# Moving the per-head query/key transposes of the retention mixer from TensorE to VectorE block transposes with a DRAM round trip

A Trainium2 kernel in raw Bass, reviewed for correctness before it was run.

## The reference

~~~python
import jax, jax.numpy as jnp
from jax import lax
import numpy as np
D_MODEL = 2048
BATCH = 1
SEQ = 256
DEPTH = 2
N_MIXERS = 2
FOX_HEADS = 16
FOX_HEAD_DIM = D_MODEL // FOX_HEADS
RET_HEADS = 8
RET_QK_DIM = D_MODEL // RET_HEADS
RET_V_DIM = 2 * RET_QK_DIM
D_FF = 4 * D_MODEL
Q_BLOCK = 128
RET_CHUNK = 128
RMS_EPS = 1e-6
ROPE_BASE = 10000.0
N_FOX = (DEPTH + 1) // 2
N_RET = DEPTH // 2
kernel_name = "fox_retnet_hybrid_trunk"
def rmsnorm(x, g):
    x32 = x.astype(jnp.float32)
    y = x32 * lax.rsqrt(jnp.mean(jnp.square(x32), axis=-1, keepdims=True) + RMS_EPS)
    return (y * g.astype(jnp.float32)).astype(x.dtype)
def fox_mixer(h, wq, wk, wv, wf, bf, wo):
    B, S, _ = h.shape
    H, dh = FOX_HEADS, FOX_HEAD_DIM
    def heads(w):
        return (h @ w).reshape(B, S, H, dh).transpose(0, 2, 1, 3).astype(jnp.float32)
    q = heads(wq) * (dh ** -0.5)
    k = heads(wk)
    v = heads(wv)
    log_f = jax.nn.log_sigmoid((h @ wf + bf).astype(jnp.float32))
    c = jnp.cumsum(log_f, axis=1).transpose(0, 2, 1)
    nb = S // Q_BLOCK
    q_blocks = q.reshape(B, H, nb, Q_BLOCK, dh).transpose(2, 0, 1, 3, 4)
    c_blocks = c.reshape(B, H, nb, Q_BLOCK).transpose(2, 0, 1, 3)
    k_pos = jnp.arange(S)
    def one_block(args):
        qi, ci, bi = args
        q_pos = bi * Q_BLOCK + jnp.arange(Q_BLOCK)
        logits = jnp.einsum('bhqd,bhkd->bhqk', qi, k) + ci[..., None] - c[:, :, None, :]
        logits = jnp.where(k_pos[None, :] <= q_pos[:, None], logits, -jnp.inf)
        p = jax.nn.softmax(logits, axis=-1)
        return jnp.einsum('bhqk,bhkd->bhqd', p, v)
    o = lax.map(one_block, (q_blocks, c_blocks, jnp.arange(nb)))
    o = o.transpose(1, 0, 3, 2, 4).reshape(B, S, H * dh)
    return o.astype(h.dtype) @ wo
def rotary(x, pos):
    half = x.shape[-1] // 2
    inv = ROPE_BASE ** (-jnp.arange(half, dtype=jnp.float32) / half)
    ang = pos[:, None] * inv[None, :]
    cos, sin = jnp.cos(ang), jnp.sin(ang)
    x1, x2 = x[..., :half], x[..., half:]
    return jnp.concatenate([x1 * cos - x2 * sin, x1 * sin + x2 * cos], axis=-1)
def retention_mixer(h, wq, wk, wv, wg, gn, wo):
    B, S, _ = h.shape
    H, dk, dv, C = RET_HEADS, RET_QK_DIM, RET_V_DIM, RET_CHUNK
    pos = jnp.arange(S, dtype=jnp.float32)
    q = (h @ wq).reshape(B, S, H, dk).transpose(0, 2, 1, 3).astype(jnp.float32)
    k = (h @ wk).reshape(B, S, H, dk).transpose(0, 2, 1, 3).astype(jnp.float32)
    v = (h @ wv).reshape(B, S, H, dv).transpose(0, 2, 1, 3).astype(jnp.float32)
    q = rotary(q, pos)
    k = rotary(k, pos) * (dk ** -0.5)
    log_gamma = jnp.log1p(-jnp.exp2(-5.0 - jnp.arange(H, dtype=jnp.float32)))
    idx = jnp.arange(C, dtype=jnp.float32)
    diff = idx[:, None] - idx[None, :]
    decay_in = jnp.where(diff >= 0,
                         jnp.exp(log_gamma[:, None, None] * jnp.maximum(diff, 0.0)), 0.0)
    q_decay = jnp.exp(log_gamma[:, None] * (idx + 1.0))[:, :, None]
    k_decay = jnp.exp(log_gamma[:, None] * (C - 1.0 - idx))[:, :, None]
    chunk_decay = jnp.exp(log_gamma * C)[:, None, None]
    nc = S // C
    qc = q.reshape(B, H, nc, C, dk).transpose(2, 0, 1, 3, 4)
    kc = k.reshape(B, H, nc, C, dk).transpose(2, 0, 1, 3, 4)
    vc = v.reshape(B, H, nc, C, dv).transpose(2, 0, 1, 3, 4)
    def step(state, xs):
        qi, ki, vi = xs
        inner = jnp.einsum('bhid,bhjd->bhij', qi, ki) * decay_in
        o = (jnp.einsum('bhij,bhje->bhie', inner, vi)
             + jnp.einsum('bhid,bhde->bhie', qi * q_decay, state))
        state = chunk_decay * state + jnp.einsum('bhjd,bhje->bhde', ki * k_decay, vi)
        return state, o
    state0 = jnp.zeros((B, H, dk, dv), jnp.float32)
    _, o = lax.scan(step, state0, (qc, kc, vc))
    o = o.transpose(1, 0, 3, 2, 4).reshape(B, S, H, dv)
    o = o * lax.rsqrt(jnp.mean(jnp.square(o), axis=-1, keepdims=True) + RMS_EPS)
    o = o.reshape(B, S, H * dv) * gn.astype(jnp.float32)
    gate = jax.nn.silu((h @ wg).astype(jnp.float32))
    return (gate * o).astype(h.dtype) @ wo
def sqrelu_mlp(h, w_up, w_down):
    return jnp.square(jax.nn.relu(h @ w_up)) @ w_down
def setup_inputs(seed: int = 0) -> dict:
    key = jax.random.key(seed)
    ks = jax.random.split(key, 24)
    D = D_MODEL
    def w(k, shape, fan_in):
        return jax.random.normal(k, shape, jnp.float32) * (fan_in ** -0.5)
    def gain(k, shape):
        return 1.0 + 0.05 * jax.random.normal(k, shape, jnp.float32)
    fd = FOX_HEADS * FOX_HEAD_DIM
    rk = RET_HEADS * RET_QK_DIM
    rv = RET_HEADS * RET_V_DIM
    return {
        "x": jax.random.normal(ks[0], (BATCH, SEQ, D), jnp.float32),
        "fox_norm": gain(ks[1], (N_FOX, D)),
        "fox_wq": w(ks[2], (N_FOX, D, fd), D),
        "fox_wk": w(ks[3], (N_FOX, D, fd), D),
        "fox_wv": w(ks[4], (N_FOX, D, fd), D),
        "fox_wf": w(ks[5], (N_FOX, D, FOX_HEADS), D),
        "fox_bf": jax.random.uniform(ks[6], (N_FOX, FOX_HEADS), jnp.float32, 1.0, 5.0),
        "fox_wo": w(ks[7], (N_FOX, fd, D), fd),
        "ret_norm": gain(ks[8], (N_RET, D)),
        "ret_wq": w(ks[9], (N_RET, D, rk), D),
        "ret_wk": w(ks[10], (N_RET, D, rk), D),
        "ret_wv": w(ks[11], (N_RET, D, rv), D),
        "ret_wg": w(ks[12], (N_RET, D, rv), D),
        "ret_gn": gain(ks[13], (N_RET, rv)),
        "ret_wo": w(ks[14], (N_RET, rv, D), rv),
        "mlp_norm": gain(ks[15], (DEPTH, D)),
        "mlp_up": w(ks[16], (DEPTH, D, D_FF), D),
        "mlp_down": w(ks[17], (DEPTH, D_FF, D), D_FF),
        "final_norm": gain(ks[18], (D,)),
    }
def reference(x, fox_norm, fox_wq, fox_wk, fox_wv, fox_wf, fox_bf, fox_wo,
              ret_norm, ret_wq, ret_wk, ret_wv, ret_wg, ret_gn, ret_wo,
              mlp_norm, mlp_up, mlp_down, final_norm):
    h = x
    for layer in range(DEPTH):
        j = layer // N_MIXERS
        if layer % N_MIXERS == 0:
            h = h + fox_mixer(rmsnorm(h, fox_norm[j]), fox_wq[j], fox_wk[j], fox_wv[j],
                              fox_wf[j], fox_bf[j], fox_wo[j])
        else:
            h = h + retention_mixer(rmsnorm(h, ret_norm[j]), ret_wq[j], ret_wk[j], ret_wv[j],
                                    ret_wg[j], ret_gn[j], ret_wo[j])
        h = h + sqrelu_mlp(rmsnorm(h, mlp_norm[layer]), mlp_up[layer], mlp_down[layer])
    return rmsnorm(h, final_norm)
_drawn_inputs = setup_inputs
def setup_inputs(seed=0):
    import zlib
    import numpy as np
    out = dict(_drawn_inputs(seed))
    spreads = {}
    factors = {'ret_gn': 3.155}
    for name, (base, spread) in spreads.items():
        noise = np.random.default_rng([zlib.crc32(name.encode()), seed]).standard_normal(out[name].shape)
        drawn = base * np.exp(spread * noise) if base else spread * noise
        out[name] = __import__('jax').numpy.asarray(drawn.astype(out[name].dtype))
    for name, factor in factors.items():
        out[name] = (out[name] * factor).astype(out[name].dtype)
    return out
~~~

## The kernel before

This version passed the check below.

Parts that the change does not touch are left out, as marked.

~~~python
from collections import namedtuple
from contextlib import ExitStack
import concourse.bass as bass
from concourse import mybir
from concourse.alu_op_type import AluOpType as ALU
F32 = mybir.dt.float32
F32R = mybir.dt.float32r
ACT = mybir.ActivationFunctionType
AX_X = mybir.AxisListType.X
P = 128
D = 2048
S = 256
TOKS = S // P
NB = 512
KT = D // P
PER_SLOT = 2
SLOTS = KT // PER_SLOT
SW = PER_SLOT * NB
RAW = 4
QUADS = D // NB
FOX_HEADS, FOX_DIM = 16, 128
HPG = NB // FOX_DIM
GROUPS = FOX_HEADS // HPG
RET_HEADS, RET_QK, RET_V = 8, 256, 512
RET_HALF = RET_HEADS // 2
D_FF = 8192
SUPER = D_FF // D
EPS = 1e-6
MASKED = -3e38
FOX_BLOCKS = GROUPS * 3 + QUADS
MLP_BLOCKS = SUPER * 2 * QUADS
RET_BLOCKS = 2 * (RET_HALF * 3 + QUADS)
WF_COLS = KT * 2 * FOX_HEADS
BLOCKS = FOX_BLOCKS + RET_BLOCKS + 2 * MLP_BLOCKS
PAIRS = MLP_BLOCKS // 2
RING = 6
RING_AT = SLOTS - RING
RING_FIRST = 0
RAW_MLP = 6
SEVEN = 7
KT_SEVEN = 4
REST = SLOTS - KT_SEVEN // PER_SLOT
B11, TAU1, TAU3, B21, TAU2, B22, TAU4 = range(SEVEN)
S1, S2, S3, S4 = range(4)
PLAIN_PAIR, SEVEN_PAIR, ONE_BLOCK = range(3)
TILES_OF = (2 * SLOTS, SEVEN + 2 * REST, SLOTS)
LOADS_OF = (2 * SLOTS, 2 * SLOTS, SLOTS)
HALF_UNITS = 2 * RET_HALF + QUADS // 2
RET_UNITS = 2 * HALF_UNITS
Unit = namedtuple("Unit", "kind block tiles loads pairs sevens ones sums first_bank")
def list_units():
    units, at = [], dict(block=FOX_BLOCKS, tiles=0, loads=0, pairs=0, sevens=0, ones=0)
    def add(kind, sums=0, first_bank="acc"):
        units.append(Unit(kind, sums=sums, first_bank=first_bank, **at))
        at["block"] += 1 if kind == ONE_BLOCK else 2
# ... lines 56 to 72 left out
UNITS = list_units()
MLP_TILES = UNITS[PAIRS].tiles
X_SUMS_OF_RET, A_SUMS_OF_RET, X_SUMS_OF_MLP = SUPER + 2, SUPER + 3, SUPER + 5
# ... lines 76 to 81 left out
LATE = {mlp_unit(m, i) for m in range(2) for i in range(2, PAIRS, 4)}
LATE_REST = 2
# ... lines 84 to 110 left out
ALL_TILES = [(u, t) for u, unit in enumerate(UNITS) for t in range(TILES_OF[unit.kind])]
# ... lines 112 to 121 left out
USED = count_used()
# ... lines 123 to 139 left out
PLACES = place_loads()
TB = 32
GRID = P // TB
OF_FOUR = QUADS - 1
RET_NORM_AT = SUPER * QUADS
MLP_NORM_AT = RET_NORM_AT + OF_FOUR
UPS_AT = (0, MLP_NORM_AT + OF_FOUR)
TURNS = UPS_AT[1] + SUPER * QUADS
def turn_of_pair(m, i):
    if i == 0:
        return MLP_NORM_AT + 2 if m else None
    if i == PAIRS - 1:
        return None if m else RET_NORM_AT
    return UPS_AT[m] + (i - 1) // 4 * QUADS + (i - 1) % 4 * 2 if (i - 1) % 4 < 2 else None
def list_staged():
    staged, of_turn = QUADS, []
    ups = SUPER * QUADS
    for quads, turns in ((ups, ups), (QUADS, OF_FOUR), (2 * RET_HEADS, 0), (QUADS, OF_FOUR), (ups, ups)):
        of_turn += [staged + q + 1 for q in range(turns)]
        staged += quads
    return of_turn
STAGED = list_staged()
C_ID, C_TRI, C_ONE, C_MASK = 0, P, 2 * P, 3 * P
C_COS = C_MASK + 3 * P
C_SIN = C_COS + TOKS * P
C_PICK = C_SIN + TOKS * P
C_END = C_PICK + HPG
XT_PIECES = ((0, 2), (2, 4), (4, 8), (8, 12), (12, 16))
WARM = 5
LO_ROW = 32
C_ROWS = LO_ROW + HPG
# ... lines 171 to 190 left out
def build_trunk(nc, x, x_t, w_stream, gains, gn, wf, bf, consts, decay, out):
    with ExitStack() as ctx:
        def sb(name, cols, dt=F32, parts=P):
            return ctx.enter_context(nc.sbuf_tensor(name, [parts, cols], dt))
        def sem(name):
            return ctx.enter_context(nc.semaphore(name))
# ... lines 197 to 252 left out
        ret_sums = cut(1024, 2 * NB)
        ret_parts = [gain[:, n * NB:(n + 1) * NB] for n in range(4)]
        v_hi, v_lo = ([part[:, (t + 1) * D - NB:(t + 1) * D] for t in range(TOKS)] for part in (aT_hi, aT_lo))
        gate_r = [cut(2048 + t * NB, NB) for t in range(TOKS)]
        inner = cut(3072, 384)
        inner_hi, inner_lo = wf_split[:, 0:3 * P], wf_split[:, 3 * P:6 * P]
        decay_t = cut(3456, 384)
        gn_t = cut(3840, RET_V)
        rot = cut(4352, 4 * S)
        y = raw
        mlp_parts = [cut(n * NB, NB) for n in range(4)]
        mlp_sums = cut(4 * NB, 2 * NB)
        more_raw = [cut(6 * NB + n * SW, SW) for n in range(RAW_MLP - RAW)]
        def mlp_raw(u, load):
            r = PLACES[u, load][0]
            return raw[:, r * SW:(r + 1) * SW] if r < RAW else more_raw[r - RAW]
        def mlp_slot(u, t):
            return RING_AT + (UNITS[u].tiles + t + RING_FIRST) % RING
        def s_cols(up):
            return slice(0, SW) if up else slice(SW, 2 * SW)
        def in_toks_and_tiles(part, quad):
            quads = part[:, :].rearrange("p (t d) -> p t d", t=TOKS)[:, :, quad * NB:(quad + 1) * NB]
            return quads.rearrange("p t (j a r) -> p t j a r", j=NB // P, a=GRID)
        fetched_tiles = evac_both[:, :].rearrange("p (a t j r) -> p t j a r", a=GRID, t=TOKS, j=NB // P)
        def bank(name):
            return ctx.enter_context(nc.psum_tensor(name, [P, NB], F32))
        acc = [bank(f"acc{t}") for t in range(TOKS)]
        tr_both = ctx.enter_context(nc.psum_tensor("tr", [P, TOKS * NB], F32))
# ... lines 281 to 283 left out
        def banks_of(u):
            return (*acc, *sc) if UNITS[u].first_bank == "acc" else (*sc, *acc)
        raw_in = [sem(f"raw_in{r}") for r in range(RAW)]
        hi_made = sem("hi_made")
        lo_made = sem("lo_made")
        w_used = sem("w_used")
        acc_done = pair("acc_done")
        acc_out = pair("acc_out")
        staged = pair("staged")
        tr_done = pair("tr_done")
        tr_hi = pair("tr_hi")
        tr_out = pair("tr_out")
        x_in = pair("x_in")
        xT_in = [sem(f"xT_in{n}") for n in range(len(XT_PIECES))]
        xT_hi_made, xT_made = sem("xT_hi_made"), sem("xT_made")
        half_in, half_hi, half_made = sem("half_in"), sem("half_hi"), sem("half_made")
        warm_set = sem("warm_set")
        gain_in = sem("gain_in")
        ident_in, const_in = sem("ident_in"), sem("const_in")
# ... lines 303 to 336 left out
        x_done, z_done, e_done, w_done = (sem(f"{n}_done") for n in ("x_bank", "z_bank", "e_bank", "w_bank"))
        x_out, z_out, e_out, w_out = (sem(f"{n}_out") for n in ("x_bank", "z_bank", "e_bank", "w_bank"))
        t1_out, p7_out = sem("t1_out"), sem("p7_out")
        u_made, v_made, g_made = sem("u_made"), sem("v_made"), sem("g_made")
        relu_made = sem("relu_made")
        folded = sem("folded")
        turned, parked, fetched = sem("turned"), sem("parked"), sem("fetched")
        turn_hi_made, turn_out = sem("turn_hi_made"), sem("turn_out")
        park = nc.dram_tensor("park", (TURNS, P, TOKS * NB), F32, kind="Internal").ap()
        block = ctx.enter_context(nc.Block())
        def wait(eng, s, value):
            if not (isinstance(value, int) and value <= 0):
                eng.wait_ge(s, value)
        def slot_cols(s, kk):
            return slice(s * SW + kk * NB, s * SW + (kk + 1) * NB)
        def tile_count(u, t):
            return UNITS[u].tiles + t + 1
        def wait_landed(eng, u, load):
            r, filled, _ = PLACES[u, load]
# ... lines 356 to 366 left out
        def wait_sum(eng, u, tau):
            eng.wait_ge(sum_made, 4 * UNITS[u].sevens + (TAU1, TAU3, TAU2, TAU4).index(tau) + 1)
        @block.sync
        def _(sp):
# ... lines 371 to 428 left out
                c = slice(n * NB, (n + 1) * NB)
                sp.dma_start(out[P:2 * P, c], y[:, D + n * NB:D + (n + 1) * NB]).then_inc(stored, 16)
            sp.wait_ge(stored, 16 * (1 + QUADS))
        @block.gpsimd
        def _(pool):
            pool.memset(wf_split[:, WF_COLS:].bitcast(F32), 0.0).then_inc(zeros_set, 1)
            pool.memset(log_f_group[:, :], 0.0).then_inc(zeros_set, 1)
            fox_staged = QUADS
            mlp_staged = SUPER * QUADS + QUADS
            ret_staged = RET_HEADS * 2 + QUADS
            last_use = [0, fox_staged, fox_staged + mlp_staged, fox_staged + mlp_staged + ret_staged]
            def load_gain(n):
                for t in range(TOKS):
                    wait(pool, staged[t], last_use[n])
                pool.dma_start(gain[:, :], gains[n]).then_inc(gain_in, 16)
            pool.wait_ge(lo_made, SLOTS)
            load_gain(0)
            load_gain(1)
            def turn(n):
                pool.wait_ge(turned, n + 1)
                pool.dma_start(park[n], stage_both[:, :]).then_inc(parked, 16)
                pool.wait_ge(parked, 16 * (n + 1))
                wait(pool, turn_out, n)
                rows = park[n].rearrange("(a c) (b k) -> b c a k", a=GRID, b=GRID)
                for g in range(GRID):
                    pool.dma_start(evac_both[g * TB:(g + 1) * TB, :].rearrange("p (a k) -> p a k", a=GRID),
                                   rows[g]).then_inc(fetched, 16)
            for n in range(MLP_NORM_AT):
                turn(n)
            pool.wait_ge(mlp_lo, MLP_TILES)
            def head(hd):
                wait(pool, inner_made, hd)
                wait(pool, gated[1], hd)
                pool.dma_start(decay_t, decay[hd]).then_inc(table_in, 16)
                pool.dma_start(gn_t, gn[hd]).then_inc(table_in, 16)
                pool.wait_ge(table_in, hd * 32 + 32)
                for t in range(TOKS):
                    pool.wait_ge(silu_made[t], hd + 1)
                    pool.tensor_tensor(gate_r[t], gate_r[t], gn_t, ALU.mult).then_inc(gated[t], 1)
            for hd in range(RET_HEADS):
                head(hd)
            load_gain(2)
            for n in range(MLP_NORM_AT, UPS_AT[1]):
                turn(n)
            for n in range(UPS_AT[1], TURNS):
# ... lines 474 to 476 left out
        def _(pe):
            T = Tally("block", "tr0", "tr1", "staged0", "staged1", "group", "ret_head")
            def product(lhs, tok, first, last, fresh=False, banks=acc):
                hi_t, lo_t = lhs
                for s in range(first, last):
                    if s == 0:
                        wait(pe, acc_out[tok], T("block"))
                        if fresh:
                            pe.wait_ge(tr_out[tok], T(f"tr{tok}"))
# ... lines 486 to 499 left out
            def batch(tok, by_act=False, blocks_ago=0):
                if by_act:
                    pe.wait_ge(acc_out[tok], T("block", 1 - blocks_ago))
                else:
                    T.up(f"staged{tok}")
                    pe.wait_ge(staged[tok], T(f"staged{tok}"))
                wait(pe, tr_out[tok], T(f"tr{tok}"))
                for j in range(NB // P):
                    m = pe.transpose(tr[tok][:, j * P:(j + 1) * P], stage[tok][:, j * P:(j + 1) * P], ident)
# ... lines 509 to 565 left out
            def cumulate():
# ... lines 567 to 574 left out
                pe.matmul(c[0:C_ROWS, 2 * P:3 * P], rows[0], ones, start=True, stop=False)
                pe.matmul(c[0:C_ROWS, 2 * P:3 * P], rows[1], tri, start=False, stop=True).then_inc(cum_done, 1)
            def scores(j):
                b = sc[j % 2]
# ... lines 579 to 587 left out
                pe.matmul(b[:, 0:P], q[:, 0:P], k[:, 0:P], start=False, stop=False)
                pe.matmul(b[:, P:3 * P], q[:, P:S], k[:, 0:S], start=False, stop=True).then_inc(score_done, 1)
            def transpose_probs(j):
                b = mix[j % 2]
# ... lines 592 to 597 left out
            def mix_values(tok, blocks_ago):
                pe.wait_ge(acc_out[tok], T("block", 1 - blocks_ago))
                pe.wait_ge(pT_out, T("group") * HPG)
                wait(pe, tr_out[tok], T(f"tr{tok}"))
                for j in range(HPG):
                    v_cols = slice(j * FOX_DIM, (j + 1) * FOX_DIM)
# ... lines 604 to 725 left out
            def seven_pair(u, lhs, between, turned=False, after_block=False, heads_done=0, end=False, first_turn=None,
# ... lines 727 to 733 left out
                pe.wait_ge(s_lo, unit.sums)
                wait(pe, v_made, unit.sevens)
                wait(pe, o_out, TOKS * heads_done)
                block_sum(u, TAU1, mix[1], lambda kk: s_part(up, S1, kk), True, True)
                pe.wait_ge(w_out if after_block else z_out, unit.pairs)
# ... lines 739 to 741 left out
                between(B21)
                wait(pe, u_made, unit.sevens)
                block_sum(u, TAU2, mix[0], lambda kk: s_part(up, S2, kk), True, True)
                between(TAU2)
# ... lines 746 to 790 left out
                seven_pair(mlp_unit(m, i), xT if i % 4 < 2 else aT, between, turned=was_normed,
                           heads_done=RET_HEADS * m, end=m == 1 and i == PAIRS - 1, first_turn=first_turn, turns=turns)
            plain_pair(mlp_unit(0, 0))
            for i in range(1, PAIRS):
                mlp_pair(0, i)
            skip_staged(OF_FOUR)
            def ret_scores(hd):
                for t in range(TOKS):
                    pe.wait_ge(tr_out[t], T(f"tr{t}"))
                q = [qkT[:, dd * S:(dd + 1) * S] for dd in range(2)]
                k = [qkT[:, (2 + dd) * S:(3 + dd) * S] for dd in range(2)]
                for dd in range(2):
                    pe.matmul(tr[0][:, 0:S], k[dd][:, 0:P], q[dd], start=(dd == 0), stop=(dd == 1))
                for dd in range(2):
                    m = pe.matmul(tr[0][:, S:S + P], k[dd][:, P:S], q[dd][:, P:S], start=(dd == 0), stop=(dd == 1))
                m.then_inc(score_done, 1)
            def ret_mix(hd):
                pe.wait_ge(inner_made, hd + 1)
                pe.wait_ge(v_made, UNITS[head_unit(hd) + 1].sevens + 1)
                pe.wait_ge(x_out, UNITS[head_unit(hd) + 1].pairs + 1)
                pe.wait_ge(v_low_made, hd + 1)
                def mix_one(t, part, v_t, first, last):
                    c = slice(part * P, (part + 1) * P)
                    pe.matmul(mix[t][:, :], inner_hi[:, c], v_hi[v_t], start=first, stop=False)
# ... lines 815 to 826 left out
                    elif hd == 0 and s % 2 == 0:
                        pe.wait_ge(turn_out, RET_NORM_AT + 1 + s // 2)
                    both_tokens(u, s, xT, s * PER_SLOT, 0, (s == 0, s == 0))
                    if hd == 0 and s == 2 or hd % RET_HALF and s == 3:
                        own()
                    if hd == 0 and s == 3 or hd % RET_HALF and s == 4:
                        pending()
            def value_gate_pair(hd):
                def between(t):
                    if t == TAU2:
                        own()
                    if t == TAU4:
                        pending()
                    if t == SEVEN + 2:
                        ret_scores(hd)
                    if t == SEVEN + REST + 2:
                        ret_mix(hd)
                seven_pair(head_unit(hd) + 1, xT, between, after_block=True, heads_done=hd)
            def wo_pair(half, n):
                def between(t):
                    if n == 0 and t == SEVEN:
                        own()
                    if n == 0 and t == SEVEN + 1:
# ... lines 850 to 860 left out
        def _(act):
            T = Tally("block", "tr0", "tr1", "squared", "group", "ret_head", "norm", "relu")
            def split(first, last, block0=False):
                for s in range(first, last):
# ... lines 865 to 873 left out
                    act.activation(w_hi[:, s * SW:(s + 1) * SW], raw[:, s % RAW * SW:(s % RAW + 1) * SW],
                                   ACT.Copy).then_inc(hi_made, 1)
            def batch_hi(tok, dst, quad):
                T.up(f"tr{tok}")
                act.wait_ge(tr_done[tok], T(f"tr{tok}"))
                act.activation(dst[:, bass.ds(quad * NB + tok * D, NB)], tr[tok][:, :],
                               ACT.Copy).then_inc(tr_hi[tok], 1)
            def batch_qk(tok, dst):
                act.wait_ge(tr_done[tok], T(f"tr{tok}", 1))
                act.activation(dst.rearrange("p (j s) -> p j s", j=4)[:, :, tok * P:(tok + 1) * P],
                               tr[tok][:, :].rearrange("p (j s) -> p j s", j=4), ACT.Copy).then_inc(tr_out[tok], 1)
                T.up(f"tr{tok}")
            def acc_to(tok, dst, func, scale):
                act.wait_ge(acc_done[tok], T("block", 1))
                act.activation(dst, acc[tok][:, :], func, scale=scale).then_inc(acc_out[tok], 1)
            def square(tok, quad, onto=None):
                wait(act, squared, T("squared"))
                act.activation(evac[tok][:, :] if onto is None else onto, h[:, bass.ds(quad * NB + tok * D, NB)], ACT.Square,
                               accum_out=sumsq[:, bass.ds(quad + tok * QUADS, 1)]).then_inc(squared, 1)
# ... lines 893 to 908 left out
            act.wait_ge(half_in, 16)
            act.activation(w_hi[:, 0:NB], raw[:, 0:NB], ACT.Copy).then_inc(half_hi, 1)
            x_hi(1)
            act.wait_ge(raw_in[0], 16)
            act.activation(w_hi[:, NB:SW], raw[:, NB:SW], ACT.Copy).then_inc(hi_made, 1)
            for s in range(1, SLOTS):
                x_hi(2 * s)
# ... lines 916 to 921 left out
            act.activation(wf_split[:, 0:WF_COLS].rearrange("p (k c h) -> p k c h", k=KT, c=2)[:, :, 0, :],
                           wf_raw.rearrange("p (k h) -> p k h", k=KT), ACT.Copy).then_inc(wf_hi_made, 1)
            square(0, 3)
            act.wait_ge(x_in[1], 16)
# ... lines 926 to 949 left out
            def probs_T(j):
                act.wait_ge(pT_done, T("group") * HPG + (j + 1))
                act.activation(pT[:, j * 384:(j + 1) * 384], mix[j % 2][:, 0:384], ACT.Copy).then_inc(pT_out, 1)
            def attend(g):
                exponentials(0)
# ... lines 955 to 979 left out
            for t in range(TOKS):
                act.wait_ge(acc_done[t], 1)
                act.activation(stage[t][:, :], mix[t][:, :], ACT.Copy, scale=factor(t, rstd)).then_inc(acc_out[t], 1)
            split(4, 5)
            batch_qk(0, kT)
# ... lines 985 to 1022 left out
            def adds_before_mlp():
                add_block(0, normed=True, batches=True)
                act.activation(mlp_parts[0], tr[1][:, :], ACT.Copy).then_inc(full_out, 1)
                T.loop(act, QUADS - 2, lambda n: add_block(n + 1, normed=True, batches=True),
                       block=1, tr0=1, tr1=1, squared=2)
            def hi(u, t):
# ... lines 1029 to 1040 left out
                act.activation(w_hi[:, slot * SW:(slot + 1) * SW], mlp_raw(u, load_of(u, t)),
                               ACT.Copy).then_inc(mlp_hi, 1)
            def s_high(count, up, sums=mlp_sums):
                act.wait_ge(s_made, count)
                act.activation(w_hi[:, s_cols(up)], sums, ACT.Copy).then_inc(s_hi, 1)
            def copy_full(u, parts=mlp_parts):
                wait(act, u_made, UNITS[u].sevens)
                act.activation(parts[0], tr[1][:, :], ACT.Copy).then_inc(full_out, 1)
            def copy_t1(u, sums_made, parts=mlp_parts):
                wait_used(act, u, B11)
                wait(act, u_made, UNITS[u].sevens)
                wait(act, s_made, sums_made)
                act.activation(parts[0], banks_of(u)[0][:, :], ACT.Copy).then_inc(t1_out, 1)
            def copy_p7(u, parts=mlp_parts):
                wait_used(act, u, TAU3)
                act.activation(parts[3], banks_of(u)[1][:, :], ACT.Copy).then_inc(p7_out, 1)
            def squared_relu(tok, done, bank, out, count, n=0):
                act.wait_ge(done, count)
                wait(act, turned, n)
                act.wait_ge(tr_out[tok], T(f"tr{tok}"))
                act.activation(tr[tok], bank[:, :], ACT.Relu).then_inc(out, 1)
                act.wait_ge(out, count)
                act.activation(tr[tok], tr[tok], ACT.Square).then_inc(staged[tok], 1)
            def squared_relu_of_sum(tok, out, count):
                act.wait_ge(out, count)
                T.up("relu")
                act.activation(tr[tok], tr[tok], ACT.Relu).then_inc(relu_made, 1)
                act.wait_ge(relu_made, T("relu"))
                act.activation(tr[tok], tr[tok], ACT.Square).then_inc(staged[tok], 1)
            def square_of_h(tok, quad, out, count):
                act.wait_ge(out, count)
                square(tok, quad, junk[:, :])
            def turn_hi(n, dst, quad):
                act.wait_ge(fetched, GRID * 16 * (n + 1))
                act.activation(in_toks_and_tiles(dst, quad), fetched_tiles, ACT.Copy).then_inc(turn_hi_made, 1)
            def first_pair():
                u, n = mlp_unit(0, 0), QUADS - 1
# ... lines 1078 to 1098 left out
            def high_v(hd, tok, src):
                act.activation(v_hi[tok], src, ACT.Copy, scale=factor(tok, rstd)).then_inc(v_hi_made[tok], 1)
            def high_v0(hd):
                u = head_unit(hd) + 1
# ... lines 1103 to 1107 left out
            def squares_of_o(hd):
                act.wait_ge(mixed, hd + 1)
                for t in range(TOKS):
                    act.activation(gate_r[t], mix[t][:, :], ACT.Square, accum_out=gsum[:, t:t + 1]).then_inc(gsq, 1)
            def root_of_o(hd):
                act.wait_ge(gmean_made, hd + 1)
                act.activation(groot, gmean, ACT.Sqrt).then_inc(groot_made, 1)
            def scaled_o(hd):
                act.wait_ge(grstd_made, hd + 1)
                for t in range(TOKS):
                    act.activation(evac[t][:, :], mix[t][:, :], ACT.Copy, scale=factor(t, grstd)).then_inc(o_out, 1)
            def silu(hd, tok):
                act.wait_ge((e_out, w_out)[tok], UNITS[head_unit(hd) + 1].pairs + 1)
                act.activation(gate_r[tok], ret_parts[2 + tok], ACT.Silu,
                               scale=factor(tok, rstd)).then_inc(silu_made[tok], 1)
            def seven_pair(u, now, was, quad, p_quad, hd=None, sums_made=0, new_sums=0, turn=None, own_turn=0):
                unit = UNITS[u]
                done = unit.pairs
                dst = xT_hi if was == "normed" else aT_hi
# ... lines 1127 to 1208 left out
            def mlp_pair_of(m, i):
                u = mlp_unit(m, i)
                was = ("plain up" if m == 0 and i == 1 else "normed" if i in (0, PAIRS - 1)
                       else "up" if (i - 1) % 4 < 2 else "down")
                new_sums = (0, X_SUMS_OF_MLP - 1)[m] + 1 + (i - 1) // 4 + 1 if (i - 1) % 4 == 0 else 0
                if m == 0 and i == PAIRS - 1:
                    new_sums = X_SUMS_OF_RET
                seven_pair(u, "up" if i % 4 < 2 else "down", was, i % 2 * 2, (i - 1) % 2 * 2, new_sums=new_sums,
                           turn=turn_of_pair(m, i), own_turn=UPS_AT[m] + i // 4 * QUADS + i % 4 * 2)
            def query_key_block(hd):
                u = head_unit(hd)
                done = UNITS[u].pairs
                if hd == 0:
                    square_of_h(0, QUADS - 2, x_out, done)
                    hi(u, 0)
                    square_of_h(1, QUADS - 2, z_out, done)
                    for t in range(1, 6):
                        hi(u, t)
                    square_of_h(0, QUADS - 1, e_out, done)
# ... lines 1228 to 1249 left out
            def value_gate_pair(hd):
# ... lines 1251 to 1277 left out
                                   scale=factor(t, rstd)).then_inc(qk_out[t], 1)
                copy_t1(u, sums_made, ret_parts)
                hi(u, TAU4)
                copy_p7(u, ret_parts)
                hi(u, 7)
                if new_sums:
                    s_high(a_sums, False, ret_sums)
                hi(u, 8)
                hi(u, 9)
                hi(u, 10)
                batch_qk(0, qkT)
                hi(u, 11)
                hi(u, 12)
                batch_qk(1, qkT)
                for t in range(13, 19):
                    hi(u, t)
            def wo_pair(half, n):
                u = wo_unit(half, n)
                if n == 0:
                    seven_pair(u, "wo", "head", 0, 0, hd=half * RET_HALF + RET_HALF - 1, sums_made=A_SUMS_OF_RET + half)
                elif half == 0:
                    seven_pair(u, "wo", "wo", 2, 0, sums_made=A_SUMS_OF_RET)
                else:
                    seven_pair(u, "wo", "normed", 2, 0, sums_made=A_SUMS_OF_RET + 1, new_sums=X_SUMS_OF_MLP,
# ... lines 1302 to 1327 left out
            c = y[:, D + n * NB:D + (n + 1) * NB]
            act.activation(c, c, ACT.Copy, scale=rstd_tok[:, 1:2]).then_inc(scaled_act, 1)
            act.wait_ge(scaled_act, 1)
            act.dma_start(out[P:2 * P, n * NB:(n + 1) * NB], c).then_inc(stored, 16)
        @block.vector
        def _(dve):
            T = Tally("block", "hi0", "hi1", "step", "norm", "mixer_norm", "group", "ret_head", "full", "folded")
# ... lines 1335 to 1350 left out
            def gained(tok, quad, dst=stage):
                dve.tensor_tensor(dst[tok][:, :], h[:, bass.ds(quad * NB + tok * D, NB)],
                                  gain[:, bass.ds(quad * NB, NB)], ALU.mult).then_inc(staged[tok], 1)
            def mean_squares():
                T.up("norm")
# ... lines 1356 to 1395 left out
            def masked(j):
                head = T("group") * HPG
                b, p, s_bank = 2 * (j % 2), probs[j % 2], sc[j % 2]
                dve.wait_ge(score_done, head + (j + 1))
                if j >= 2:
                    dve.wait_ge(pT_done, head + (j - 1))
# ... lines 1402 to 1418 left out
            def gate_rows_out():
                dve.wait_ge(gate_done, 1)
                dve.tensor_copy(gate_rows, sc[1][0:2 * FOX_HEADS, 0:S]).then_inc(gate_out, 1)
            def log_sigmoid():
                dve.wait_ge(gate_turned, 1)
# ... lines 1424 to 1560 left out
            def h_quad(tok, quad):
                return h[:, tok * D + quad * NB:tok * D + (quad + 1) * NB]
            def fold(tok, quad, part, scaled=True):
                if scaled:
                    ins = dve.scalar_tensor_tensor(h_quad(tok, quad), part, inv_ms[:, tok:tok + 1], h_quad(tok, quad),
# ... lines 1566 to 1582 left out
            def turn_blocks(n):
                for t in range(TOKS):
                    dve.wait_ge(staged[t], STAGED[n])
                wait(dve, parked, 16 * n)
                dve.transpose(stage_both[:, :].rearrange("p (b m r) -> p m b r", b=GRID, r=TB),
                              tr_both[:, :].rearrange("p (m b c) -> p m b c", b=GRID, c=TB)).then_inc(turned, 1)
            def turn_lo(n, dst_hi, dst_lo, quad):
                dve.wait_ge(turn_hi_made, n + 1)
                dve.tensor_tensor(in_toks_and_tiles(dst_lo, quad), fetched_tiles,
                                  in_toks_and_tiles(dst_hi, quad).bitcast(F32), ALU.subtract).then_inc(turn_out, 1)
            def turned_sums(n):
                s = [mlp_sums[:, k * 2 * P:(k + 1) * 2 * P].rearrange("p (j a r) -> p j a r", j=2, a=GRID)
                     for k in range(4)]
                (a11, a12), (a21, a22) = ([fetched_tiles[:, t, j:j + 2] for j in (0, 2)] for t in range(TOKS))
                dve.wait_ge(fetched, GRID * 16 * (n + 1))
                step(dve.tensor_tensor(s[S1], a21, a22, ALU.subtract))
                step(dve.tensor_tensor(s[S2], a11, s[S1], ALU.subtract))
                dve.tensor_tensor(s[S3], a11, a21, ALU.subtract)
                dve.tensor_tensor(s[S4], a12, s[S2], ALU.subtract).then_inc(s_made, 1)
            def sum_to(dst, bank, part, done, out, count):
                dve.wait_ge(done, count)
                dve.tensor_tensor(dst, bank[:, :], part, ALU.add).then_inc(out, 1)
            def low_v(hd, tok, src):
                dve.wait_ge(v_hi_made[tok], hd + 1)
# ... lines 1607 to 1624 left out
            def gated_out(hd, tok):
                dve.wait_ge(gated[tok], hd + 1)
                dve.wait_ge(o_out, TOKS * (hd + 1))
                dve.tensor_tensor(stage[tok][:, :], evac[tok][:, :], gate_r[tok], ALU.mult).then_inc(staged[tok], 1)
            def u_part(u, parts):
                wait_used(dve, u, TAU2)
                dve.wait_ge(t1_out, UNITS[u].sevens + 1)
                dve.tensor_tensor(parts[1], parts[0], mix[0][:, :], ALU.subtract).then_inc(u_made, 1)
# ... lines 1633 to 1652 left out
            def seven_pair(u, now, was, quad, p_quad, hd=None, normed=False, new_sums=0, end=False, turn=None,
# ... lines 1654 to 1767 left out
                if up:
                    wait(dve, turned, own_turn)
                    sum_to(tr[1], acc[1], u_sum, z_done, z_out, done + 1)
                elif u not in LATE:
# ... lines 1772 to 1778 left out
            def mlp_pair(m, i):
                was = ("plain up" if m == 0 and i == 1 else "normed" if i in (0, PAIRS - 1)
                       else "up" if (i - 1) % 4 < 2 else "down")
                new_sums = (0, X_SUMS_OF_MLP - 1)[m] + 1 + (i - 1) // 4 + 1 if (i - 1) % 4 == 0 else 0
                if m == 0 and i == PAIRS - 1:
                    new_sums = X_SUMS_OF_RET
                seven_pair(mlp_unit(m, i), "up" if i % 4 < 2 else "down", was, i % 2 * 2, (i - 1) % 2 * 2,
                           normed=m == 0 and i >= PAIRS - 2, new_sums=new_sums, end=m == 1 and i == PAIRS - 1,
                           turn=turn_of_pair(m, i), own_turn=UPS_AT[m] + i // 4 * QUADS + i % 4 * 2)
            staged_by_mlp = QUADS + SUPER * QUADS + QUADS
            def rotated(hd, tok):
                dve.wait_ge(qk_out[tok], hd + 1)
                e = evac[tok][:, :].rearrange("p (m f d) -> p m f d", m=2, f=2)
                o = stage[tok][:, :].rearrange("p (m f d) -> p m f d", m=2, f=2)
                r = [rot[:, k * S:(k + 1) * S].rearrange("p (m d) -> p m d", m=2) for k in range(4)]
                cos, sin = (const[:, c + tok * P:c + (tok + 1) * P].unsqueeze(1).broadcast_to([P, 2, P])
                            for c in (C_COS, C_SIN))
                dve.tensor_tensor(r[0], e[:, :, 0, :], cos, ALU.mult)
                dve.tensor_tensor(r[1], e[:, :, 1, :], sin, ALU.mult)
                dve.tensor_tensor(r[2], e[:, :, 0, :], sin, ALU.mult)
                step(dve.tensor_tensor(r[3], e[:, :, 1, :], cos, ALU.mult))
                dve.tensor_tensor(o[:, :, 0, :], r[0], r[1], ALU.subtract)
                dve.tensor_tensor(o[:, :, 1, :], r[2], r[3], ALU.add).then_inc(staged[tok], 1)
            def decayed(hd):
                dve.wait_ge(score_done, FOX_HEADS + hd + 1)
                dve.wait_ge(table_in, hd * 32 + 32)
                step(dve.tensor_tensor(inner, tr[0][:, 0:3 * P], decay_t, ALU.mult))
                step(dve.tensor_copy(inner_hi, inner))
                dve.tensor_tensor(inner_lo, inner, inner_hi.bitcast(F32), ALU.subtract).then_inc(inner_made, 1)
            def query_key_block(hd):
                u = head_unit(hd)
                done = UNITS[u].pairs
# ... lines 1811 to 1849 left out
            def value_gate_pair(hd):
# ... lines 1851 to 1870 left out
                    s_sums(aT_hi, aT_lo, ret_sums, ret_parts)
                lo(u, B21)
                if hd == 0:
                    norm_for_mixer()
                lo(u, TAU2)
                tau4(u)
                lo(u, B22)
                rotated(hd, 0)
                lo(u, TAU4)
                dve.wait_ge(staged[0], staged_by_mlp + 2 * hd + 1)
                rotated(hd, 1)
                lo(u, 7)
                if new_sums:
                    s_low(A_SUMS_OF_RET + hd // RET_HALF, False, ret_sums)
                lo(u, 8)
                lo(u, 9)
                lo(u, 10)
                u_part(u, ret_parts)
                lo(u, 11)
                v_part(u, ret_parts)
                lo(u, 12)
                g_part(u, ret_parts)
                for t in range(13, 16):
                    lo(u, t)
                decayed(hd)
                for t in range(16, 19):
                    lo(u, t)
            def wo_pair(half, n):
                u = wo_unit(half, n)
                if n == 0:
                    seven_pair(u, "wo", "head", 0, 0, hd=half * RET_HALF + RET_HALF - 1, normed=half == 1)
                elif half == 0:
                    seven_pair(u, "wo", "wo", 2, 0)
                else:
                    seven_pair(u, "wo", "normed", 2, 0, normed=True, new_sums=X_SUMS_OF_MLP, turn=MLP_NORM_AT)
            adds_before_mlp()
# ... lines 1907 to 2006 left out
def kernel(x, fox_norm, fox_wq, fox_wk, fox_wv, fox_wf, fox_bf, fox_wo, ret_norm, ret_wq, ret_wk, ret_wv,
# ... lines 2008 to 2030 left out
    ins = [nc.dram_tensor(f"in_{n}", v.shape, F32, kind="ExternalInput").ap() for n, v in arrays.items()]
    out = nc.dram_tensor("out", (S, D), F32, kind="ExternalOutput").ap()
# ... lines 2033 to 2036 left out
~~~

## The change

The change takes the transposes of the rotated queries and keys off TensorE in all eight retention heads. VectorE transposes 32x32 blocks of `stage_both` into `evac_both`, the GpSimd queue parks the result in `qk_park` and fetches it into `qkT` with the block grid exchanged, and ScalarE copies it into column order in `ret_qkT`, which reuses the rotary scratch `rot`. The score matmuls move later in the value/gate pair so the round trip can hide behind weight tiles. The counts of `staged` are lowered to match, since rotation now signals `rotated_made`.

~~~diff
--- before.py
+++ after.py
@@ -153,9 +153,9 @@
     return UPS_AT[m] + (i - 1) // 4 * QUADS + (i - 1) % 4 * 2 if (i - 1) % 4 < 2 else None
 def list_staged():
     staged, of_turn = QUADS, []
     ups = SUPER * QUADS
-    for quads, turns in ((ups, ups), (QUADS, OF_FOUR), (2 * RET_HEADS, 0), (QUADS, OF_FOUR), (ups, ups)):
+    for quads, turns in ((ups, ups), (QUADS, OF_FOUR), (RET_HEADS, 0), (QUADS, OF_FOUR), (ups, ups)):
         of_turn += [staged + q + 1 for q in range(turns)]
         staged += quads
     return of_turn
 STAGED = list_staged()
@@ -258,8 +258,10 @@
         inner_hi, inner_lo = wf_split[:, 0:3 * P], wf_split[:, 3 * P:6 * P]
         decay_t = cut(3456, 384)
         gn_t = cut(3840, RET_V)
         rot = cut(4352, 4 * S)
+        ret_qkT = rot
+        qk_tiles = qkT.rearrange("p (a t j r) -> p t j a r", a=GRID, t=TOKS, j=NB // P)
         y = raw
         mlp_parts = [cut(n * NB, NB) for n in range(4)]
         mlp_sums = cut(4 * NB, 2 * NB)
         more_raw = [cut(6 * NB + n * SW, SW) for n in range(RAW_MLP - RAW)]
@@ -289,8 +291,10 @@
         w_used = sem("w_used")
         acc_done = pair("acc_done")
         acc_out = pair("acc_out")
         staged = pair("staged")
+        rotated_made, qk_turned, qk_parked, qk_fetched, qk_made = (
+            sem(name) for name in ("rotated_made", "qk_turned", "qk_parked", "qk_fetched", "qk_made"))
         tr_done = pair("tr_done")
         tr_hi = pair("tr_hi")
         tr_out = pair("tr_out")
         x_in = pair("x_in")
@@ -342,8 +346,9 @@
         folded = sem("folded")
         turned, parked, fetched = sem("turned"), sem("parked"), sem("fetched")
         turn_hi_made, turn_out = sem("turn_hi_made"), sem("turn_out")
         park = nc.dram_tensor("park", (TURNS, P, TOKS * NB), F32, kind="Internal").ap()
+        qk_park = nc.dram_tensor("qk_park", (RET_HEADS, P, TOKS * NB), F32, kind="Internal").ap()
         block = ctx.enter_context(nc.Block())
         def wait(eng, s, value):
             if not (isinstance(value, int) and value <= 0):
                 eng.wait_ge(s, value)
@@ -434,9 +439,9 @@
             pool.memset(wf_split[:, WF_COLS:].bitcast(F32), 0.0).then_inc(zeros_set, 1)
             pool.memset(log_f_group[:, :], 0.0).then_inc(zeros_set, 1)
             fox_staged = QUADS
             mlp_staged = SUPER * QUADS + QUADS
-            ret_staged = RET_HEADS * 2 + QUADS
+            ret_staged = RET_HEADS + QUADS
             last_use = [0, fox_staged, fox_staged + mlp_staged, fox_staged + mlp_staged + ret_staged]
             def load_gain(n):
                 for t in range(TOKS):
                     wait(pool, staged[t], last_use[n])
@@ -455,13 +460,23 @@
                                    rows[g]).then_inc(fetched, 16)
             for n in range(MLP_NORM_AT):
                 turn(n)
             pool.wait_ge(mlp_lo, MLP_TILES)
+            def turn_qk(hd):
+                pool.wait_ge(qk_turned, hd + 1)
+                pool.dma_start(qk_park[hd], evac_both[:, :]).then_inc(qk_parked, 16)
+                pool.wait_ge(qk_parked, 16 * (hd + 1))
+                wait(pool, score_done, FOX_HEADS + hd)
+                rows = qk_park[hd].rearrange("(a c) (b k) -> b c a k", a=GRID, b=GRID)
+                for g in range(GRID):
+                    pool.dma_start(qkT[g * TB:(g + 1) * TB, :].rearrange("p (a k) -> p a k", a=GRID),
+                                   rows[g]).then_inc(qk_fetched, 16)
             def head(hd):
                 wait(pool, inner_made, hd)
                 wait(pool, gated[1], hd)
                 pool.dma_start(decay_t, decay[hd]).then_inc(table_in, 16)
                 pool.dma_start(gn_t, gn[hd]).then_inc(table_in, 16)
+                turn_qk(hd)
                 pool.wait_ge(table_in, hd * 32 + 32)
                 for t in range(TOKS):
                     pool.wait_ge(silu_made[t], hd + 1)
                     pool.tensor_tensor(gate_r[t], gate_r[t], gn_t, ALU.mult).then_inc(gated[t], 1)
@@ -796,10 +811,10 @@
             skip_staged(OF_FOUR)
             def ret_scores(hd):
                 for t in range(TOKS):
                     pe.wait_ge(tr_out[t], T(f"tr{t}"))
-                q = [qkT[:, dd * S:(dd + 1) * S] for dd in range(2)]
-                k = [qkT[:, (2 + dd) * S:(3 + dd) * S] for dd in range(2)]
+                pe.wait_ge(qk_made, hd + 1)
+                q, k = ([ret_qkT[:, (part + dd) * S:(part + dd + 1) * S] for dd in range(2)] for part in (0, 2))
                 for dd in range(2):
                     pe.matmul(tr[0][:, 0:S], k[dd][:, 0:P], q[dd], start=(dd == 0), stop=(dd == 1))
                 for dd in range(2):
                     m = pe.matmul(tr[0][:, S:S + P], k[dd][:, P:S], q[dd][:, P:S], start=(dd == 0), stop=(dd == 1))
@@ -832,13 +847,9 @@
                     if hd == 0 and s == 3 or hd % RET_HALF and s == 4:
                         pending()
             def value_gate_pair(hd):
                 def between(t):
-                    if t == TAU2:
-                        own()
-                    if t == TAU4:
-                        pending()
-                    if t == SEVEN + 2:
+                    if t == SEVEN + 6:
                         ret_scores(hd)
                     if t == SEVEN + REST + 2:
                         ret_mix(hd)
                 seven_pair(head_unit(hd) + 1, xT, between, after_block=True, heads_done=hd)
@@ -1113,8 +1124,9 @@
                 act.wait_ge(gmean_made, hd + 1)
                 act.activation(groot, gmean, ACT.Sqrt).then_inc(groot_made, 1)
             def scaled_o(hd):
                 act.wait_ge(grstd_made, hd + 1)
+                act.wait_ge(qk_parked, 16 * (hd + 1))
                 for t in range(TOKS):
                     act.activation(evac[t][:, :], mix[t][:, :], ACT.Copy, scale=factor(t, grstd)).then_inc(o_out, 1)
             def silu(hd, tok):
                 act.wait_ge((e_out, w_out)[tok], UNITS[head_unit(hd) + 1].pairs + 1)
@@ -1214,8 +1226,12 @@
                 if m == 0 and i == PAIRS - 1:
                     new_sums = X_SUMS_OF_RET
                 seven_pair(u, "up" if i % 4 < 2 else "down", was, i % 2 * 2, (i - 1) % 2 * 2, new_sums=new_sums,
                            turn=turn_of_pair(m, i), own_turn=UPS_AT[m] + i // 4 * QUADS + i % 4 * 2)
+            def queries_and_keys(hd):
+                act.wait_ge(qk_fetched, GRID * 16 * (hd + 1))
+                act.activation(ret_qkT.rearrange("p (j t a r) -> p t j a r", j=NB // P, t=TOKS, a=GRID),
+                               qk_tiles, ACT.Copy).then_inc(qk_made, 1)
             def query_key_block(hd):
                 u = head_unit(hd)
                 done = UNITS[u].pairs
                 if hd == 0:
@@ -1283,14 +1299,12 @@
                 if new_sums:
                     s_high(a_sums, False, ret_sums)
                 hi(u, 8)
                 hi(u, 9)
-                hi(u, 10)
-                batch_qk(0, qkT)
-                hi(u, 11)
-                hi(u, 12)
-                batch_qk(1, qkT)
-                for t in range(13, 19):
+                for t in range(10, 15):
+                    hi(u, t)
+                queries_and_keys(hd)
+                for t in range(15, 19):
                     hi(u, t)
             def wo_pair(half, n):
                 u = wo_unit(half, n)
                 if n == 0:
@@ -1784,9 +1798,8 @@
                     new_sums = X_SUMS_OF_RET
                 seven_pair(mlp_unit(m, i), "up" if i % 4 < 2 else "down", was, i % 2 * 2, (i - 1) % 2 * 2,
                            normed=m == 0 and i >= PAIRS - 2, new_sums=new_sums, end=m == 1 and i == PAIRS - 1,
                            turn=turn_of_pair(m, i), own_turn=UPS_AT[m] + i // 4 * QUADS + i % 4 * 2)
-            staged_by_mlp = QUADS + SUPER * QUADS + QUADS
             def rotated(hd, tok):
                 dve.wait_ge(qk_out[tok], hd + 1)
                 e = evac[tok][:, :].rearrange("p (m f d) -> p m f d", m=2, f=2)
                 o = stage[tok][:, :].rearrange("p (m f d) -> p m f d", m=2, f=2)
@@ -1797,9 +1810,13 @@
                 dve.tensor_tensor(r[1], e[:, :, 1, :], sin, ALU.mult)
                 dve.tensor_tensor(r[2], e[:, :, 0, :], sin, ALU.mult)
                 step(dve.tensor_tensor(r[3], e[:, :, 1, :], cos, ALU.mult))
                 dve.tensor_tensor(o[:, :, 0, :], r[0], r[1], ALU.subtract)
-                dve.tensor_tensor(o[:, :, 1, :], r[2], r[3], ALU.add).then_inc(staged[tok], 1)
+                dve.tensor_tensor(o[:, :, 1, :], r[2], r[3], ALU.add).then_inc(rotated_made, 1)
+            def turn_qk_blocks(hd):
+                dve.wait_ge(rotated_made, TOKS * (hd + 1))
+                dve.transpose(evac_both[:, :].rearrange("p (b m r) -> p m b r", b=GRID, r=TB),
+                              stage_both[:, :].rearrange("p (m b c) -> p m b c", b=GRID, c=TB)).then_inc(qk_turned, 1)
             def decayed(hd):
                 dve.wait_ge(score_done, FOX_HEADS + hd + 1)
                 dve.wait_ge(table_in, hd * 32 + 32)
                 step(dve.tensor_tensor(inner, tr[0][:, 0:3 * P], decay_t, ALU.mult))
@@ -1876,11 +1893,12 @@
                 tau4(u)
                 lo(u, B22)
                 rotated(hd, 0)
                 lo(u, TAU4)
-                dve.wait_ge(staged[0], staged_by_mlp + 2 * hd + 1)
+                dve.wait_ge(rotated_made, TOKS * hd + 1)
                 rotated(hd, 1)
                 lo(u, 7)
+                turn_qk_blocks(hd)
                 if new_sums:
                     s_low(A_SUMS_OF_RET + hd // RET_HALF, False, ret_sums)
                 lo(u, 8)
                 lo(u, 9)
@@ -1889,13 +1907,11 @@
                 lo(u, 11)
                 v_part(u, ret_parts)
                 lo(u, 12)
                 g_part(u, ret_parts)
-                for t in range(13, 16):
+                for t in range(13, 19):
                     lo(u, t)
                 decayed(hd)
-                for t in range(16, 19):
-                    lo(u, t)
             def wo_pair(half, n):
                 u = wo_unit(half, n)
                 if n == 0:
                     seven_pair(u, "wo", "head", 0, 0, hd=half * RET_HALF + RET_HALF - 1, normed=half == 1)
~~~

## The check

The check is the build for the chip, then a run in the instruction-level simulator with its race detector on. The run must end, and the outputs must be finite and agree with the reference within bounds. The ways it can end:

A. it passes
B. a data race: two accesses to the same memory (SBUF, PSUM or DRAM) that nothing orders, a PSUM bank conflict among them
C. a semaphore race: a wait that different increments can meet, or an increment or clear that is not ordered with a wait and can change what the wait sees
D. deadlock or hang: instructions wait on each other for ever, whether the build finds the cycle, the simulator stops, or the run times out
E. NaN or inf turns up in an output or on the way
F. wrong values: finite, but they differ from the reference by more than the check allows
G. a read of memory that was never written or still holds another tile's data, or an access out of bounds
H. the build refuses the kernel: no space, an operand or instruction that the hardware rules do not allow, or a check of the builder such as low-precision accumulation
I. the chip stops the program with an error

## The review, before the run

**Layout.**
- The Trainium skill ("VectorE: DVE Perf Modes") says the VectorE transpose works on independent 32x32 blocks. So `evac[a*32+c, b, m, r] = stage[a*32+r, m, b, c]`.
- The fetch `"(a c) (b k) -> b c a k"` puts that value at partition `b*32+c`, columns `(a, m, r)`, with `m = (t j)`.
- `qk_tiles` reads `(a t j r)`, and the destination is `(j t a r)`. The column is `j*256 + t*128 + a*32 + r`, which is feature block by token.
- Blocks 0 and 1 are q, and 2 and 3 are k, matching `for part in (0, 2)`. All sizes are 1024. The access patterns have the rank of the existing `turn_hi`.

**`rot` as `ret_qkT`, the riskiest reuse.**
- VectorE's scratch reads end before ScalarE writes. The chain is `rotated_made`, `qk_turned`, `qk_parked`, `qk_fetched`.
- PE reads after `pe.wait_ge(qk_made, hd + 1)`.
- The next `rotated(hd+1, 0)` follows `decayed(hd)`, which waits `score_done` at `FOX_HEADS + hd + 1`.
- `more_raw[1]` covers columns 4096 to 5120 and overlaps `rot` at 4352. The loads of the second MLP already had to wait for `inner` or `gn_t`. `inner_made` follows the last scores, and so does the silu/`gated` path through the gate banks. The SP lines are hidden, so this rests on inference.

**`evac_both`.**
- The transpose writes it after both rotations have read it.
- The park DMA reads it. The next writer is `scaled_o`, which now has `act.wait_ge(qk_parked, 16 * (hd + 1))`. The next head's query/key copy is later on ScalarE.

**`stage_both`.**
- `rotated` waits `qk_out`, which follows the query/key block where PE's `own()`/`pending()` read the stage.
- `gated_out` comes later on VectorE than the transpose and waits for `o_out`, which `scaled_o` raises after its wait for `qk_parked`; the park follows `qk_turned`.

**`qkT`.**
- The fetch waits `score_done` at `FOX_HEADS + hd`. That implies `qk_made` of the previous head, so ScalarE's read is over.
- The region may alias `mlp_parts`. The fetch also follows `turn_qk_blocks`, later in VectorE's stream than the rotation that released the old `batch_qk(0, qkT)`.

**`tr[0]`.**
- One batch per token leaves PE and ScalarE together, so the `tr` tallies stay equal.
- Scores overwrite `tr[0]` after `tr_out`. They also follow `decayed(hd-1)`, through `qk_made`.

**Counts.**
- Per token, `staged` is 4, 20, 24 after the retention norm, then 32 after eight `gated_out`, then 36.
- `STAGED` gives 33, 34, 35 for the second MLP norm turns. `ret_staged` gives 36 for the final gain. Both match.
- `rotated_made` reaches 2 per head. `qk_fetched` gets 64 per head and is awaited at `GRID * 16 * (hd + 1)`. The Trainium skill ("DMA: Bandwidth & Descriptors") requires the full count, and the code waits for it.
- Increments for the next head are all gated behind this head's waits, so no wait can be met by another head's increment.

**Deadlock.**
- ScalarE stalls between tiles 14 and 15, PE stalls at `SEVEN + 6` = 13, and VectorE stops at `lo(u, 15)`.
- The transpose was issued after `lo(u, 7)`, and GpSimd's earlier waits concern head `hd-1`. So `qk_fetched` arrives without further progress from any of the three.
- With `RING` = 6, tile 18 needs only tile 12 consumed, and PE has consumed it before it waits at 13.
- Hence `lo` 13 to 18 and then `decayed` can finish before PE needs `inner_made` at tile 15.

**Numerics and uninitialised reads.**
- The four fetches cover all 128 partitions and 1024 columns. `qk_park` is fully written first.
- `rot` is fp32, as its rotary arithmetic without bitcasts shows. The scores lose no precision.

**Least trust:** the second life of `rot` against hidden loads into `more_raw`, and any hidden absolute count on `staged`. The visible counts were all adjusted.

Chances: A 84%, B 6%, C 1%, D 4%, E 0.5%, F 2%, G 0.5%, H 1.5%, I 0.5%.

Forecast: A

## The result

The version passed the check. It also gave the right result on a Trainium2 chip.

## Which parts matter

Each of these was run through the same check:

- the change without its part at lines 459 to 801 (from `def head(hd):`) of the kernel before: deadlocked ("DeadlockException: Deadlock detected! / simulate(): machine quiescent with 36 timeline(s) still parked — deadlock: /   core 0 I-16430: parked on SemWait { wait: SyncWait { sync_type: semaphore, id: 116, ant_name: Some("qk_fetched"), wait_mode: sem_ge_imm, wait_value: Some(64), wait_reg: None }, receive_overhead_ns: 8 }")
- the change without its part at lines 1218 to 1788 (from `def query_key_block(hd):`) of the kernel before: deadlocked ("DeadlockException: Deadlock detected! / simulate(): machine quiescent with 44 timeline(s) still parked — deadlock: /   core 0 I-16490: parked on SemWait { wait: SyncWait { sync_type: semaphore, id: 118, ant_name: Some("tr_done0"), wait_mode: sem_ge_imm, wait_value: Some(18), wait_reg: None }, receive_overhead_ns: 8 }")

## Why

**The round trip ends.**
- In ScalarE's code, `queries_and_keys(hd)` stands after `hi(u, t)` for tile 14. It waits on `qk_fetched` at `GRID * 16 * (hd + 1)`, which is 64 for head 0.
- Only `turn_qk(hd)` on GpSimd raises that semaphore. In `head(hd)` it stands after two waits on earlier heads and before `silu_made`. VectorE's `turn_qk_blocks(hd)` stands just after `lo(u, 7)`. So the holders can act before ScalarE reaches its wait.
- The run without the GpSimd and score part parks on `qk_fetched` with `wait_value: Some(64)`. That is head 0's wait, and nothing is left to raise it.
- A slip with the same result would be `turn_qk(hd)` after the `silu_made` waits. `silu` needs `e_out` and `w_out` of the same pair, and ScalarE still owes tiles 15 to 18 there (not run).

**The transpose tallies leave in pairs.**
- PE lost `own()` at `TAU2` and `pending()` at `TAU4`. ScalarE lost `batch_qk(0, qkT)` and `batch_qk(1, qkT)`.
- In the run without the ScalarE part, `batch_qk(0, qkT)` is back after `hi(u, 10)`, and PE's two hooks are still gone.
- ScalarE waits there, before tile 11. PE's next transposes on `tr[0]` stand later and need that tile. The message shows the wait on `tr_done0` at 18. That it comes from `batch_qk` is inferred, and 18 cannot be counted out from the lines shown. The same run also lost `queries_and_keys`, which alone raises `qk_made`, so PE could not have passed `ret_scores` either.

**The count of `staged`.**
- Rotation now raises `rotated_made`, so a head adds one per token to `staged`, from `gated_out`. The sum is 4 + 16 + 4 + 8 = 32.
- `(RET_HEADS, 0)` then asks for 33, 34 and 35 in the second MLP norm. The old `2 * RET_HEADS` would have asked for 41 first, which staging could not reach at that point (not run).
- `dve.wait_ge(rotated_made, TOKS * hd + 1)` replaces a wait for `staged[0]` at 25 in head 0. At that point it stands at 24, so keeping the old line would have stopped VectorE (not run).

**The buffers that are used again.**
- `rot` is scratch for `rotated`, then holds `ret_qkT`. The chain `rotated_made`, `qk_turned`, `qk_parked`, `qk_fetched` ends VectorE's reads before ScalarE writes. PE reads after `pe.wait_ge(qk_made, hd + 1)`. The next `rotated` stands after `decayed(hd)`, which waits for `score_done`.
- `qkT` is refilled after `wait(pool, score_done, FOX_HEADS + hd)`. The previous scores come after the previous `qk_made`, so ScalarE's copy out of `qkT` is over.
- `evac_both` is read by the park DMA. `scaled_o` waits for `qk_parked`. The order also follows without that line: `scaled_o` depends on `mixed`, thus on the scores and on `qk_made`, which follows the fetch. A run without that line is not shown.

**The ring.** `decayed` now stands after `lo` of tile 18, while PE wants `inner_made` at tile 15. Six slots mean that tile 18 needs the slot of tile 12, which PE has used by then.

**What stays open.** The loads into `more_raw[1]`, columns 4096 to 5120, overlap `rot`, which starts at 4352. The pass shows that no race was reported there, not which hidden line orders them. The place of `qkT` and its dtype are not shown either. No run took out one wait by itself.

## On a chip

The version also gave the right result on a Trainium2 chip, but the runs shown do not say how much its DMA timing varied. The fetch reads DRAM that the park DMA has just written; the Trainium skill ("DMA: Bandwidth & Descriptors") says that sharing a queue does not order two such DMAs and that the full completion count does. The code waits for that count in `pool.wait_ge(qk_parked, 16 * (hd + 1))`, so on this point the pass does not lean on simulator timing.

## The review in hindsight

The forecast was right. The step that decided it was to place the stalled engines in code order: "So `qk_fetched` arrives without further progress from any of the three." The run that took out the GpSimd and score part parked on that semaphore at 64, which shows that the fetch is needed; no run moved it. The other run agrees with the remark that one batch per token leaves PE and ScalarE together: with ScalarE's side put back alone, an instruction, by inference ScalarE's, parked on `tr_done0`.

One step was thinner than it reads. For a possible alias of `qkT`, the review says that the fetch follows `turn_qk_blocks`, "later in VectorE's stream than the rotation that released the old `batch_qk(0, qkT)`". That compares with VectorE only. The old write was also behind ScalarE's own work up to `hi(u, 10)`, and a DMA released after `lo(u, 7)` is not. The printed positions show this loss of order. Nothing came of it in the run.

For `evac_both` the review leaned on the new `qk_parked` wait alone, although the chain through `qk_made` already gives that order.

## What to carry to other kernels

When work moves from one engine to another, remove its waits and its increments in pairs: both runs with a part left out stopped because one side of a handshake was missing. Place the new producer in its engine's code before any wait that needs the stalled consumer to go on. Recount by hand each absolute count on a semaphore that lost increments. A DMA that reads what another DMA wrote is not ordered by sharing its queue; a wait for the first one's full completion count orders it.
